# A change to a kernel

A Trainium2 kernel in raw Bass for eight cores. Each change is traced through the code before it is run; then its result is given, and at the end why.

## The inputs

From the reference program:

~~~python
D_MODEL = 1024
BATCH = 1
SEQ = 512
DEPTH = 1
CHUNK = 64
D_MIX = D_MODEL
D_SSM = D_MIX // 2
SSM_GROUP = 16
N_SSM_GROUPS = D_SSM // SSM_GROUP
SSM_STATE = 64
D_CONV = D_MIX - D_SSM
CONV_WIDTH = 31
D_IN_PROJ = D_SSM + 2 * D_CONV
PEER_HEADS = 8
PEER_KEYS = 128
PEER_EXPERTS = PEER_KEYS * PEER_KEYS
PEER_TOPK = 16
PEER_DKEY = 256
PEER_HALF = PEER_DKEY // 2
PEER_BLOCK = 128
EPS = 1e-6
DT_MIN = 0.001
DT_MAX = 0.1
kernel_name = "hybrid_s5_conformer_peer_block"
~~~

The reference program's inputs, by name, type and shape, before any split over the cores:

~~~text
x: float32 [1, 512, 1024]
norm1_g: float32 [1, 1024]
w_in: float32 [1, 1024, 1536]
lam_re: float32 [1, 32, 64]
lam_im: float32 [1, 32, 64]
log_dt: float32 [1, 32]
ssm_b_re: float32 [1, 32, 64, 16]
ssm_b_im: float32 [1, 32, 64, 16]
ssm_c_re: float32 [1, 32, 16, 64]
ssm_c_im: float32 [1, 32, 16, 64]
ssm_d: float32 [1, 512]
glu_w: float32 [1, 32, 16, 16]
glu_b: float32 [1, 512]
conv_w: float32 [1, 31, 512]
conv_b: float32 [1, 512]
conv_ln_g: float32 [1, 512]
conv_ln_b: float32 [1, 512]
w_out: float32 [1, 1024, 1024]
norm2_g: float32 [1, 1024]
peer_wq: float32 [1, 1024, 2048]
peer_k1: float32 [1, 128, 128]
peer_k2: float32 [1, 128, 128]
peer_u: float32 [1, 16384, 1024]
peer_v: float32 [1, 16384, 1024]
final_g: float32 [1024]
~~~

## The kernel

This version passes the check below. Parts that the changes do not touch are left out, as marked.

~~~python
from contextlib import ExitStack
import numpy as np
import concourse.bass as bass
from concourse import mybir
F32 = mybir.dt.float32
F32R = mybir.dt.float32r
U32 = mybir.dt.uint32
ALU = mybir.AluOpType
ACT = mybir.ActivationFunctionType
AX_X = mybir.AxisListType.X
CORES = 8
P = 128
D = 1024
T = 512
OWN = T // CORES
NC = D // P
BANK = 512
GROUPS, CH, STATE = 32, 16, 64
PAIRS = GROUPS // 2
D_SSM = GROUPS * CH
SUB = P // CH
NSUB = T // SUB
OWN_SUB = OWN // SUB
PAST = NSUB - OWN_SUB
RUN = 8
RUNS = PAST // RUN
REV, FWD, NEAR, FAR = slice(0, SUB), slice(SUB, 2 * SUB), slice(2 * SUB, 2 * SUB + RUN), slice(
    2 * SUB + RUN, 2 * SUB + RUN + RUNS)
NK = 2 * SUB + RUN + RUNS
HALF_SUB = SUB // 2
D_CONV = D - D_SSM
CT = D_CONV // P
WIDTH = 31
XC = 96
C0 = XC - OWN - (WIDTH - 1)
HALO = XC - OWN
H_OWN, H_ALL = D_CONV // 2, D_CONV // 2 + D_CONV // 4
HEADS, KEYS, TOPK = 8, 128, 16
HP = HEADS // 2
EXPERTS = KEYS * KEYS
EPS = 1e-6
NEG = -3.0e38
U_SLOTS, V_SLOTS = 10, 11
BATCH = 4
V_LAG = 2 * BATCH + 1
ROUTE_AFTER = 1
BATCHES = HP * TOPK // BATCH
PER_HP = TOPK // BATCH
LHS_SLOTS = 4
HALF = PAIRS // 2
V_G1, V_G2, V_LG, V_LB, V_CB, V_GB = 0, 8, 16, 20, 24, 28
V_CW = 32
V_D = V_CW + CT * WIDTH
NV = V_D + CT
S_LR, S_LI, S_DT, S_BR, S_BI = (PAIRS * i for i in (0, 1, 2, 3, 3 + CH))
NS = S_BI + PAIRS * CH
PW = 2 * CH
QUADS = P // PW
TWO_PI = (6.28125, 0.0019350051879882812, 3.019916050e-07)
PER_TURN = 0.15915494309189535
MAGIC = 12582912.0
TURN = 6.283185
HOLDS = 4
REG_C = 21600
SUM_AT = 3
SUMS_AT = (3, 4, 5)
LAGS_FIRST = 2
TABLES_AFTER = {1: (4, 5), 2: (6, 7)}
LN_AFTER = 1
CONV_ORDER = (2, 0, 1, 3)
class Chain:
    def __init__(self, eng, sem):
        self.eng, self.sem, self.n = eng, sem, 0
    def step(self, ins):
        ins.then_inc(self.sem, 1)
        self.n += 1
        self.eng.wait_ge(self.sem, self.n)
def gather_order():
    n = HP * TOPK
    order = [("u", i) for i in range(V_LAG)]
    for i in range(V_LAG, n):
        order += [("u", i), ("v", i - V_LAG)]
    return order + [("v", i) for i in range(n - V_LAG, n)]
def build(nc, vecs, ssm, wdiag_d, cblk_d, bt_d, xw_d, xc_d, xr_d, winu_d, winc_d, wout_d, wq_d, bd_d, keys_d, g2_d, gf_d, u_tab, v_tab,
          out_d):
    with ExitStack() as ctx:
        def sb(name, shape, dt=F32):
            return ctx.enter_context(nc.sbuf_tensor(name, shape, dt))
        def sem(name):
            return ctx.enter_context(nc.semaphore(name))
        def sems(text):
            return map(sem, text.split())
        vec = sb("vec", [P, NV])
        ident = sb("ident", [P, P])
        mean_w = sb("mean_w", [P, P])
# ... lines 96 to 104 left out
        xn = sb("xn", [P, D])
        hc = sb("hc", [P, CT, XC])
        cv = sb("cv", [P, CT, OWN])
        cv_sq = sb("cv_sq", [P, CT, OWN])
        ln_std = sb("ln_std", [P, OWN])
# ... lines 110 to 123 left out
        yc = sb("yc", [P, CT, OWN])
        reg_a = sb("reg_a", [P, 4 * 4096])
        xw = reg_a[:, 0:4096].rearrange("p (k t) -> p k t", k=NC)
        winu = reg_a[:, 4096:8192].rearrange("p (k n) -> p k n", k=NC)
        winc = reg_a[:, 8192:16384].rearrange("p (h k n) -> p h k n", h=2, k=NC)
        xg = reg_a[:, 12288:16384].rearrange("p (k t) -> p k t", k=NC)
        u_sb = reg_a[:, 0:2048].rearrange("p (g j h) -> p g j h", g=GROUPS, j=4)
        u_sub = reg_a[:, 2048:4096].rearrange("p (g c) -> p g c", g=GROUPS)
        u_nat = reg_a[:, 4096:6144].rearrange("p (j n) -> p j n", j=4)
        sq_part = reg_a[:, 4096:4096 + T]
        z_prod = reg_a[:, 6144:6144 + 4 * HALF * PAST].rearrange("p (i a c) -> p i a c", i=4, a=HALF)
        reg_b = sb("reg_b", [P, 8192])
        sq = reg_b[:, 0:4096].rearrange("p (k t) -> p k t", k=NC)
# ... lines 137 to 152 left out
        topi = sb("topi", [P, 2, TOPK], U32)
        seli = sb("seli", [P, TOPK], U32)
        pos_u = sb("pos_u", [P, 2, TOPK], U32)
        TAB = PAIRS * NK
        reg_c = sb("reg_c", [P, REG_C])
        at = 0
        def cut(n):
            nonlocal at
            at += n
            return reg_c[:, at - n:at]
        m1_flat = cut(2 * PAIRS * P)
        m1 = m1_flat.rearrange("p (r a m) -> p r a m", r=2, a=PAIRS)
        ab_prod = m1_flat[:, PAIRS * P:].rearrange("p (a k h) -> p a k h", a=PAIRS, k=SUB)
        prm = cut(NS)
        c_flat = cut(2 * PAIRS * PW)
        c_in = c_flat.rearrange("p (r a m) -> p r a m", r=2, a=PAIRS)
        kd = c_flat.rearrange("p (n m) -> p n m", m=PW)
        masked = cut(2 * PAIRS * PW)
        kt = masked.rearrange("p (n e h) -> p n e h", e=2, h=CH)
        phase, half_sin = (masked[:, i * TAB:(i + 1) * TAB].rearrange("p (a k) -> p a k", a=PAIRS) for i in range(2))
        yT, y_sig, ys = (masked[:, i * CT * OWN:(i + 1) * CT * OWN].rearrange("p (a t) -> p a t", a=CT) for i in range(3))
        mag, cos, sin, pr, pi = (cut(TAB).rearrange("p (a k) -> p a k", a=PAIRS) for _ in range(5))
        neg_pi, decay, d_r, d_i, w_r, w_i, q_0, q_1 = (
            cut(PAIRS * SUB).rearrange("p (a k) -> p a k", a=PAIRS) for _ in range(8))
        small = cut(18 * PAIRS).rearrange("p (i a) -> p i a", i=18)
        ab_flat = cut(2 * PAIRS * P)
        ab_r, ab_i = (ab_flat[:, i * PAIRS * P:(i + 1) * PAIRS * P].rearrange("p (a j h) -> p a j h", a=PAIRS, j=SUB)
                      for i in range(2))
        own_s = [ab_flat[:, i * PAIRS * OWN:(i + 1) * PAIRS * OWN].rearrange("p (a t) -> p a t", a=PAIRS)
                 for i in range(4)]
        c_eff = cut(2 * PAIRS * PW).rearrange("p (r a m) -> p r a m", r=2, a=PAIRS)
        kernel_flat = cut(CT * SUB * P)
        kernels = kernel_flat.rearrange("p (n m) -> p n m", m=P)
        uT, u_skip = (cut(CT * OWN).rearrange("p (a t) -> p a t", a=CT) for _ in range(2))
        s_run, s_far = (cut(4 * HALF * RUNS).rearrange("p (i a q) -> p i a q", i=4, a=HALF) for _ in range(2))
        s_red = cut(4 * HALF).rearrange("p (i a) -> p i a", i=4)
        own_part = cut(2 * P).rearrange("p (i t) -> p i t", i=2)
        cprod = [reg_a[:, o:o + OWN * WIDTH].rearrange("p (t k) -> p t k", t=OWN) for o in (6144, 0, 2048, 4096)]
        wq = [reg[:, o:o + 4096].rearrange("p (k n) -> p k n", k=NC)
              for reg, o in ((reg_c, 0), (reg_a, 12288), (reg_a, 0), (reg_a, 8192))]
        uring = reg_c[:, 0:U_SLOTS * 1024].rearrange("p (s n) -> p s n", s=U_SLOTS)
        vring = reg_c[:, U_SLOTS * 1024:(U_SLOTS + V_SLOTS) * 1024].rearrange("p (s n) -> p s n", s=V_SLOTS)
        PS = ctx.enter_context(nc.psum_tensor("PS", [P, 8, BANK], F32))
        vec_in, prm_in, xc_in, misc_in, gb_in = sems("vec_in prm_in xc_in misc_in gb_in")
        chunk_in = [sem(f"chunk_in{k}") for k in range(NC)]
        w0_in = sem("w0_in")
        xg_done, ssum_done, xd_done, ftot_done = sems("xg_done ssum_done xd_done ftot_done")
        winc_in = [sem(f"winc_in{k}") for k in range(2)]
        wout_in = [sem(f"wout_in{k}") for k in range(2)]
        wq0_in = [sem(f"wq0_in{k}") for k in range(2)]
        wq_in = [sem(f"wq_in{k}") for k in range(HP)]
        const_ok, dve_chain, pool_chain = sems("const_ok dve_chain pool_chain")
        sq_done, sq_added, sq_out, own_sq_out, ms_done, std_done, rstd_done = sems(
            "sq_done sq_added sq_out own_sq_out ms_done std_done rstd_done")
        cb_in, warm_zero, kernels_zero = sems("cb_in warm_zero kernels_zero")
        dt_done, exps_done, mag_done, angle_done, trig_done = sems("dt_done exps_done mag_done angle_done trig_done")
        abr_done, abi_done, ceff_done, mask_done = sems("abr_done abi_done ceff_done mask_done")
        u_done, u_out, nat_out, uto_done, uto_out, skip_done = sems(
            "u_done u_out nat_out uto_done uto_out skip_done")
        m1_part, m1_out, ut_done, us_out_act, us_out_dve, z_done, z_read, s_ready, e_done = sems(
            "m1_part m1_out ut_done us_out_act us_out_dve z_done z_read s_ready e_done")
        kt_done, kt_out, kd_done, kernels_out = sems("kt_done kt_out kd_done kernels_out")
        y_done, y_out, gate_done, gsig_done, ys_done = sems("y_done y_out gate_done gsig_done ys_done")
        xcs_done, xcsq_done, v_done, g_done, gs_done, h_done, ht_done, hc_done = sems(
            "xcs_done xcsq_done v_done g_done gs_done h_done ht_done hc_done")
        cv_done, mean_done, cen_done, cvsq_done, var_done, lnstd_done, hn_done, yc_done = sems(
            "cv_done mean_done cen_done cvsq_done var_done lnstd_done hn_done yc_done")
        wo_done, x2_done, ss2_done, std2_done, rstd2_done, x2t_done, x2t_out, xn_done = sems(
            "wo_done x2_done ss2_done std2_done rstd2_done x2t_done x2t_out xn_done")
        q_done, q_out, qt_done, qt_out, s_done, s_used, top_done, eid_done, negmax_done, exp_done = sems(
            "q_done q_out qt_done qt_out s_done s_used top_done eid_done negmax_done exp_done")
        dots_done, gelu_done, lhs_done, v_used, u_used, peer_done, fin_done, fss_done, fstd_done, y_ready = sems(
            "dots_done gelu_done lhs_done v_used u_used peer_done fin_done fss_done fstd_done y_ready")
        out_stored = sem("out_stored")
        cprod_done, cprod_act, cprod_dve, fgain_done, frstd_done = sems(
            "cprod_done cprod_act cprod_dve fgain_done frstd_done")
        u_full = [sem(f"u_full{s}") for s in range(U_SLOTS)]
        v_full = [sem(f"v_full{s}") for s in range(V_SLOTS)]
        block = ctx.enter_context(nc.Block())
        order = gather_order()
        def taps_of(a):
            own = hc[:, a, C0:C0 + OWN]
            w = vec[:, V_CW + a * WIDTH:V_CW + (a + 1) * WIDTH].rearrange("p (o k) -> p o k", o=1)
            return (bass.AP(tensor=own.tensor, offset=own.offset, ap=[*own.ap, [1, WIDTH]]),
                    w.broadcast_to([P, OWN, WIDTH]))
        def outer(k, c0):
            n = k.shape[-1]
            return (k.rearrange("p a (k o) -> p a k o", o=1).broadcast_to([P, PAIRS, n, CH]),
                    prm[:, c0:c0 + PAIRS * CH].rearrange("p (a o h) -> p a o h", a=PAIRS, o=1).broadcast_to(
                        [P, PAIRS, n, CH]))
        @block.sync
        def _(sp):
            for k in range(NC):
                if k == 0:
                    sp.dma_start(vec[:], vecs).then_inc(vec_in, 16)
                sp.dma_start(xw[:, k, :], xw_d[:, k, :]).then_inc(chunk_in[k], 16)
                sp.dma_start(winu[:, k, :], winu_d[:, k, :]).then_inc(chunk_in[k] if k else w0_in, 16)
                if k == 0:
                    sp.dma_start(prm, ssm).then_inc(prm_in, 16)
            sp.dma_start(xc, xc_d).then_inc(xc_in, 16)
            sp.dma_start(c_in, cblk_d).then_inc(cb_in, 16)
            sp.dma_start(winc[:, 0], winc_d[:, 0]).then_inc(winc_in[0], 16)
            sp.dma_start(bd[:], bd_d).then_inc(misc_in, 16)
            sp.dma_start(keyT[:], keys_d).then_inc(misc_in, 16)
            for h in range(2):
                sp.dma_start(xr[h * OWN:(h + 1) * OWN, :], xr_d[h * OWN:(h + 1) * OWN, h * BANK:(h + 1) * BANK]
                             ).then_inc(misc_in, 16)
            sp.wait_ge(sq_added, 2)
            sp.dma_start(wout[:, 0:CT, :], wout_d[:, 0:CT, :]).then_inc(wout_in[0], 16)
            sp.wait_ge(u_done, 4)
            sp.dma_start(winc[:, 1], winc_d[:, 1]).then_inc(winc_in[1], 16)
            sp.wait_ge(z_done, 2)
            for i in range(2):
                half = slice(i * CT, (i + 1) * CT)
                sp.dma_start(wq[0][:, half], wq_d[0][:, half]).then_inc(wq0_in[i], 16)
            sp.wait_ge(g_done, 1)
            sp.dma_start(wq[3], wq_d[3]).then_inc(wq_in[3], 16)
            sp.wait_ge(ht_done, 1)
            sp.dma_start(wout[:, CT:NC, :], wout_d[:, CT:NC, :]).then_inc(wout_in[1], 16)
            sp.wait_ge(v_done, 1)
            sp.dma_start(wq[1], wq_d[1]).then_inc(wq_in[1], 16)
            sp.wait_ge(cv_done, CT)
            sp.dma_start(wq[2], wq_d[2]).then_inc(wq_in[2], 16)
            sp.wait_ge(wo_done, 1)
            sp.dma_start(g2b, g2_d).then_inc(gb_in, 16)
            for h in range(2):
                sp.dma_start(gfb[h * OWN:(h + 1) * OWN, :], gf_d[h * OWN:(h + 1) * OWN, h * BANK:(h + 1) * BANK]
                             ).then_inc(gb_in, 16)
            sp.wait_ge(y_ready, 1)
            sp.dma_start(out_d[:, 0:BANK], y_out_sb[0:OWN, :]).then_inc(out_stored, 16)
            sp.wait_ge(out_stored, 32)
        @block.gpsimd
        def _(pool):
            for table, each in ((kk, (1, 1)), (kf, (SUB, SUB * RUN))):
                for part, base, step in ((REV, SUB - 1, -1), (FWD, 1, 1), (NEAR, 0, each[0]), (FAR, 0, each[1])):
                    pool.iota(table[:, part], [[step, part.stop - part.start]], base=base, channel_multiplier=0,
                              allow_small_or_imprecise_dtypes=True).then_inc(pool_chain, 1)
            pool.iota(pid[:], [[0, 1]], base=0, channel_multiplier=1).then_inc(pool_chain, 1)
            pool.memset(ident[:], 0.0).then_inc(pool_chain, 1)
            pool.memset(dup_eye[:], 0.0).then_inc(pool_chain, 1)
            pool.memset(ones[:], 1.0).then_inc(const_ok, 1)
            pool.memset(epsc[:], EPS).then_inc(const_ok, 1)
            pool.memset(nth[:], 1.0 / 32).then_inc(const_ok, 1)
            pool.memset(mean_w[:], 1.0 / D_CONV).then_inc(const_ok, 1)
            pool.iota(iota16[:], [[1, TOPK]], base=0, channel_multiplier=0,
                      allow_small_or_imprecise_dtypes=True).then_inc(const_ok, 1)
            pool.wait_ge(pool_chain, 11)
            pool.affine_select(out=ident[:], in_=ident[:], compare_op=ALU.not_equal, fill=1.0, base=0,
                               pattern=[[-1, P]], channel_multiplier=1).then_inc(const_ok, 1)
            for n, base in enumerate((0, -OWN, OWN)):
                if n:
                    pool.wait_ge(pool_chain, 11 + n)
                pool.affine_select(out=dup_eye[:], in_=dup_eye[:], compare_op=ALU.not_equal, fill=1.0, base=base,
                                   pattern=[[-1, P]], channel_multiplier=1).then_inc(const_ok if n == 2 else pool_chain, 1)
            tt = pool.tensor_tensor
            pool.memset(kernel_flat, 0.0).then_inc(kernels_zero, 1)
            pool.wait_ge(hc_done, 2)
            pool.wait_ge(cprod_dve, 2)
            tt(cprod[3], *taps_of(3), ALU.mult).then_inc(cprod_done, 1)
            n_u = n_v = 0
            pool.wait_ge(y_done, 1)
            for kind, n in order:
                hp, k = divmod(n, TOPK)
                if kind == "u":
                    if k % 8 == 0:
                        pool.wait_ge(eid_done, n // 8 + 1)
                    s = n_u % U_SLOTS
                    if n_u >= U_SLOTS:
                        pool.wait_ge(u_used, n_u - U_SLOTS + 1)
                    pool.indirect_dma_start(uring[:, s, :], None, u_tab, bass.IndirectOffsetOnAxis(
                        ap=eid[:, hp, k:k + 1], axis=0)).then_inc(u_full[s], 16)
                    n_u += 1
                else:
                    s = n_v % V_SLOTS
                    if n_v >= V_SLOTS:
                        pool.wait_ge(v_used, n_v - V_SLOTS + 1)
                    pool.indirect_dma_start(vring[:, s, :], None, v_tab, bass.IndirectOffsetOnAxis(
                        ap=eid[:, hp, k:k + 1], axis=0)).then_inc(v_full[s], 16)
                    n_v += 1
        @block.scalar
        def _(act):
            act.wait_ge(warm_zero, 1)
            act.activation(warm[:], warm[:], ACT.Exp)
            act.wait_ge(vec_in, 16)
            def window_chunk(k):
                act.wait_ge(chunk_in[k], 32 if k else 16)
                act.activation(xg[:, k, :], xw[:, k, :], ACT.Copy, scale=vec[:, V_G1 + k:V_G1 + k + 1]
                               ).then_inc(xg_done, 1)
                act.activation(sq[:, k, :], xw[:, k, :], ACT.Square).then_inc(sq_done, 1)
            window_chunk(0)
            act.wait_ge(prm_in, 16)
            act.activation(small[:, 0, :], prm[:, S_DT:S_DT + PAIRS], ACT.Exp).then_inc(dt_done, 1)
            window_chunk(1)
            act.wait_ge(exps_done, 1)
            act.activation(mag, mag, ACT.Exp).then_inc(mag_done, 1)
# ... lines 348 to 368 left out
            def input_table(n):
                act.wait_ge(m1_part, n + 1)
                act.activation(m1[:, n // 4, (n % 4) * 4:(n % 4) * 4 + 4, :].rearrange("p a m -> p (a m)"),
                               PS[:, (5, 7)[n % 2], :], ACT.Copy).then_inc(m1_out, 1)
            def u_rows(j):
                act.wait_ge(u_done, j + 1)
                act.activation(u_sb[:, :, j, :], PS[:, j, :].rearrange("p (g h) -> p g h", g=GROUPS), ACT.Copy,
                               scale=rstd[:, j:j + 1]).then_inc(u_out, 1)
                act.activation(u_nat[:, j, :], PS[:, j, :], ACT.Copy, scale=rstd[:, j:j + 1]).then_inc(nat_out, 1)
# ... lines 378 to 390 left out
            for b in (0, 2):
                act.wait_ge(ut_done, b + 1)
                act.activation(u_sub[:, b * SUB:(b + 1) * SUB, :].rearrange("p g c -> p (g c)"), PS[:, b, :], ACT.Copy
                               ).then_inc(us_out_act, 1)
            act.wait_ge(kernels_zero, 1)
            act.wait_ge(kd_done, 1)
            for q in range(QUADS):
# ... lines 398 to 406 left out
            for a in range(CT):
                act.activation(u_skip[:, a], uT[:, a], ACT.Copy, scale=vec[:, V_D + a:V_D + a + 1]).then_inc(skip_done, 1)
            act.wait_ge(g_done, 1)
            for i, cols in enumerate((slice(0, H_OWN), slice(H_OWN, H_ALL))):
                act.activation(g_sig[:, cols], PS[:, 4, cols], ACT.Sigmoid, scale=rstd[:, T // P + i:T // P + i + 1]
                               ).then_inc(gs_done, 1)
            act.wait_ge(ht_done, 1)
            act.activation(hc[:].rearrange("p (e b) t -> p e b t", e=2)[:, :, :, HALO:XC],
                           PS[:, 7, 0:2 * P].rearrange("p (b e t) -> p e b t", b=2, e=2), ACT.Copy).then_inc(hc_done, 1)
            act.activation(hc[:, :, 0:HALO], PS[:, 7, 2 * P:3 * P].rearrange("p (a t) -> p a t", a=CT), ACT.Copy
                           ).then_inc(hc_done, 1)
            act.wait_ge(hc_done, 2)
            for k in range(WIDTH):
                ins = act.activation(cprod[1][:, :, k], hc[:, 1, C0 + k:C0 + k + OWN], ACT.Copy,
                                     scale=vec[:, V_CW + WIDTH + k:V_CW + WIDTH + k + 1])
            ins.then_inc(cprod_act, 1)
            act.wait_ge(y_done, 1)
            act.activation(yT.rearrange("p a t -> p (a t)"), PS[:, 6, 0:CT * OWN], ACT.Gelu).then_inc(y_out, 1)
            act.wait_ge(gate_done, CT)
            for a in range(CT):
                act.activation(y_sig[:, a, :], PS[:, 3, a * OWN:(a + 1) * OWN], ACT.Sigmoid,
                               bias=vec[:, V_GB + a:V_GB + a + 1]).then_inc(gsig_done, 1)
            act.activation(warm[:], epsc[:], ACT.Sqrt)
            act.wait_ge(cen_done, 1)
            act.activation(cv_sq[:], cv[:], ACT.Square).then_inc(cvsq_done, 1)
            act.wait_ge(var_done, 1)
            act.activation(ln_std[:], PS[:, 7, OWN:2 * OWN], ACT.Sqrt, bias=epsc[:]).then_inc(lnstd_done, 1)
            act.wait_ge(hn_done, 1)
            for a in range(CT):
                act.activation(yc[:, a], cv[:, a, :], ACT.Silu, bias=vec[:, V_LB + a:V_LB + a + 1],
                               scale=vec[:, V_LG + a:V_LG + a + 1]).then_inc(yc_done, 1)
            act.activation(warm[:], epsc[:], ACT.Sqrt)
            act.wait_ge(x2_done, 1)
# ... lines 440 to 443 left out
            def query(hp):
                act.wait_ge(q_done, hp + 1)
                act.activation(q_sb[:], PS[:, hp % 2, 0:2 * P], ACT.Copy, scale=ss2[:, 2:3]).then_inc(q_out, 1)
                act.wait_ge(qt_done, hp + 1)
                act.activation(qT[:].rearrange("p i n -> p (i n)"), PS[:, 2, 0:2 * P], ACT.Copy).then_inc(qt_out, 1)
            def exps(hp):
                act.wait_ge(negmax_done, hp + 1)
                act.activation(gates[:, hp, :], selv[:, hp, :], ACT.Exp, bias=gstat[:, hp, 0:1]).then_inc(exp_done, 1)
# ... lines 452 to 470 left out
        def _(pe):
            def square_sums(half):
                pe.wait_ge(const_ok, 7)
                for q in range(4):
                    k = half * 4 + q
                    pe.wait_ge(sq_done, k + 1)
                    mm = pe.matmul(PS[q * 32:(q + 1) * 32, 7, :], ones[:], sq[:, k, :], start=(half == 0),
                                   stop=(half == 1))
                mm.then_inc(sq_added, 1)
            def own_square_sums():
                pe.wait_ge(xcsq_done, 1)
                for k in range(NC):
                    q = k % 4
                    mm = pe.matmul(PS[q * 32:(q + 1) * 32, 6, 0:XC], ones[:], xc_sq[:, k, :], start=(k < 4),
                                   stop=(k >= 4))
                mm.then_inc(own_sq_out, 1)
            def mean_squares():
                pe.wait_ge(sq_out, 3)
                for j in range(T // P):
                    pe.matmul(PS[:, 4, j:j + 1], sq_part[:, j * P:(j + 1) * P], nth[:], start=True, stop=True)
                for i in range(2):
                    j = T // P + i
                    mm = pe.matmul(PS[:, 4, j:j + 1], own_part[:, i], nth[:], start=True, stop=True)
                mm.then_inc(ms_done, 1)
            def input_table(n):
                bank = PS[:, (5, 7)[n % 2], :]
                if n >= 2:
                    pe.wait_ge(m1_out, n - 1)
                else:
                    pe.wait_ge(sq_out, 1)
                pe.wait_ge((abr_done, abi_done)[n // 4], 1)
                for a in range(4):
                    src = (ab_r, ab_i)[n // 4][:, (n % 4) * 4 + a].rearrange("p j h -> p (j h)")
                    mm = pe.transpose(bank[:, a * P:(a + 1) * P], src, ident[:])
                mm.then_inc(m1_part, 1)
            def u_product(k, j):
                return pe.matmul(PS[:, j, :], xg[:, k, j * P:(j + 1) * P], winu[:, k, :], start=(k == 0),
                                 stop=(k == NC - 1))
# ... lines 509 to 532 left out
            def sub_inputs(b):
                pe.wait_ge(u_out, 4)
                pe.wait_ge(nat_out, b + 1)
                for g in range(b * SUB, (b + 1) * SUB):
                    for j2 in range(2):
                        rows = slice(j2 * 64, (j2 + 1) * 64)
                        mm = pe.matmul(PS[rows, b, (g % SUB) * NSUB:(g % SUB + 1) * NSUB],
                                       u_sb[rows, g].rearrange("p j h -> p (j h)"), ident[rows, rows], start=True,
                                       stop=True)
                mm.then_inc(ut_done, 1)
            def sub_states(half):
                pe.wait_ge(us_out_act, half + 1)
                pe.wait_ge(us_out_dve, half + 1)
                pe.wait_ge(m1_out, 8)
                for ri in range(2):
                    for g in range(half * GROUPS // 2, (half + 1) * GROUPS // 2):
                        a, rows = g // 2, slice((g % 2) * STATE, (g % 2 + 1) * STATE)
                        mm = pe.matmul(PS[rows, 2 * half + ri, (a % HALF) * NSUB:(a % HALF + 1) * NSUB],
                                       m1[:, ri, a, rows], u_sub[:, g, :], start=True, stop=True)
                mm.then_inc(z_done, 1)
            def y_part(a):
                return PS[a % 4 * PW:(a % 4 + 1) * PW, 6, (a // 4) * OWN:(a // 4 + 1) * OWN]
            def own_kernels():
                pe.wait_ge(ceff_done, 1)
                pe.wait_ge(m1_out, 7)
                for a in range(PAIRS):
                    for ri, ab in enumerate((ab_r, ab_i)):
                        mm = pe.matmul(PS[a % 4 * PW:(a % 4 + 1) * PW, 5, (a // 4) * P:(a // 4 + 1) * P],
                                       c_eff[:, ri, a, :], ab[:, a].rearrange("p j h -> p (j h)"), start=(ri == 0),
                                       stop=(ri == 1), skip_group_check=True)
                mm.then_inc(kt_done, 1)
            def own_inputs():
                for j in range(HALF_SUB):
                    for a in range(CT):
                        for j2 in range(2):
                            rows = slice(j2 * 64 + 32, j2 * 64 + 64)
                            mm = pe.transpose(PS[:, (4, 7)[j2], (j * CT + a) * 32:(j * CT + a + 1) * 32],
                                              u_nat[rows, j, a * P:(a + 1) * P], ident[rows, rows])
                mm.then_inc(uto_done, 1)
# ... lines 572 to 585 left out
                    for q in range(4):
                        mm = pe.matmul(bank[q * HALO:(q + 1) * HALO, H_OWN:H_ALL], xc[:, k, 0:HALO],
                                       winc[:, half, k, q * P:(q + 1) * P], **flags[k])
                mm.then_inc((g_done, v_done)[half], 1)
            def skip_term():
                pe.wait_ge(kernels_out, QUADS)
                pe.wait_ge(skip_done, CT)
                pe.matmul(PS[:, 6, 0:CT * OWN], ident[:], u_skip.rearrange("p a t -> p (a t)"), start=True, stop=False,
                          skip_group_check=True)
            def own_block(lags):
                for lag in lags:
                    for a in range(CT):
                        pe.matmul(PS[:, 6, a * OWN:(a + 1) * OWN].rearrange("p (c j) -> p c j", j=SUB)[:, :, lag:SUB],
                                  kernels[:, a * SUB + SUB - 1 - lag, :],
                                  uT[:, a, :].rearrange("p (c j) -> p c j", j=SUB)[:, :, 0:SUB - lag], start=False,
                                  stop=False, skip_group_check=True)
            def state_outputs(half):
                pe.wait_ge(e_done, half + 1)
                for a in range(half * HALF, (half + 1) * HALF):
                    for i in range(4):
                        mm = pe.matmul(y_part(a), c_eff[:, i // 2, a, :], own_s[i][:, a, :], start=False,
                                       stop=(half == 1 and i == 3), skip_group_check=True)
                return mm
            own_kernels()
            for b in range(4):
                sub_inputs(b)
            sub_states(0)
            sub_states(1)
            own_inputs()
            conv_product(0)
            conv_product(1)
            skip_term()
            own_block(range(LAGS_FIRST))
            pe.wait_ge(h_done, 2)
            for b in range(2):
                pe.transpose(PS[:, 7, b * P:(b + 1) * P], h_sb[:, b * P:(b + 1) * P], ident[:])
            pe.transpose(PS[:, 7, 2 * P:3 * P], h_sb[:, H_OWN:H_ALL], ident[:]).then_inc(ht_done, 1)
            own_block(range(LAGS_FIRST, SUB))
            state_outputs(0)
            state_outputs(1).then_inc(y_done, 1)
            def keep_clock(n):
                for _ in range(n):
                    pe.matmul(PS[:, 5, 0:2 * KEYS], ident[:], keyT[:].rearrange("p i n -> p (i n)"), start=True,
                              stop=True)
            pe.wait_ge(misc_in, 64)
            pe.wait_ge(y_out, 1)
            pe.wait_ge(z_read, 3)
            for a in range(CT):
                pe.matmul(PS[:, 3, a * OWN:(a + 1) * OWN], bd[:, a, :], yT[:, a, :], start=True, stop=True
                          ).then_inc(gate_done, 1)
            pe.wait_ge(h_done, 2)
            keep_clock(HOLDS)
            def project(lhs, w, start=False, stop=False):
                for h in range(2):
                    mm = pe.matmul(PS[h * OWN:(h + 1) * OWN, 4, :], lhs, w[:, h * BANK:(h + 1) * BANK], start=start,
                                   stop=stop)
                return mm
            def mean_of(x, col, tiles, done=None):
                for i, a in enumerate(tiles):
                    if done is None:
                        pe.wait_ge(cv_done, i + 1)
                    mm = pe.matmul(PS[:, 7, col:col + OWN], mean_w[:], x[:, a, :], start=(i == 0), stop=(i == CT - 1))
                mm.then_inc(done or mean_done, 1)
            mean_of(cv, 0, CONV_ORDER)
            pe.wait_ge(ys_done, 1)
            pe.wait_ge(wout_in[0], 16)
            for a in range(CT):
                project(ys[:, a], wout[:, a], start=(a == 0))
                if a == LN_AFTER:
                    pe.wait_ge(cvsq_done, 1)
                    mean_of(cv_sq, OWN, range(CT), var_done)
            pe.wait_ge(wout_in[1], 16)
            for a in range(CT):
                pe.wait_ge(yc_done, a + 1)
                mm = project(yc[:, a], wout[:, CT + a], stop=(a == CT - 1))
# ... lines 661 to 665 left out
            def queries(hp):
                if hp > 0:
                    pe.wait_ge(wq_in[hp], 16)
                if hp >= 2:
                    pe.wait_ge(q_out, hp - 1)
                for k in range(NC):
# ... lines 672 to 674 left out
                    for e in range(2):
                        mm = pe.matmul(PS[e * OWN:(e + 1) * OWN, hp % 2, 0:2 * P], x2T[:, k, :],
                                       wq[hp][:, k, e * 2 * P:(e + 1) * 2 * P], start=(k == 0), stop=(k == NC - 1))
                    if hp == 0 and k == SUM_AT:
                        pe.wait_ge(ss2_done, 1)
                        pe.matmul(PS[:, 5, 0:1], dup_eye[:], ss2[:, 0:1], start=True, stop=True).then_inc(ssum_done, 1)
                mm.then_inc(q_done, 1)
            def scores(hp):
                pe.wait_ge(q_out, hp + 1)
                for i in range(2):
                    mm = pe.transpose(PS[:, 2, i * P:(i + 1) * P], q_sb[:, i * P:(i + 1) * P], ident[:])
                mm.then_inc(qt_done, 1)
                pe.wait_ge(qt_out, hp + 1)
                if hp >= 2:
                    pe.wait_ge(s_used, hp - 1)
                for i in range(2):
                    mm = pe.matmul(PS[:, (3, 7)[hp % 2], i * P:(i + 1) * P], qT[:, i, :], keyT[:, i, :], start=True,
                                   stop=True)
                mm.then_inc(s_done, 1)
            def both_heads():
                pe.wait_ge(std2_done, 1)
                for h in range(2):
                    rows = slice(h * OWN, (h + 1) * OWN)
                    mm = pe.matmul(PS[:, 5 + h, :], dup_eye[rows, :], xr[rows, :], start=True, stop=True)
                mm.then_inc(xd_done, 1)
# ... lines 700 to 716 left out
        def _(dve):
            ch = Chain(dve, dve_chain)
            step = ch.step
            tt, ts, stt = dve.tensor_tensor, dve.tensor_scalar, dve.scalar_tensor_tensor
            dt, lrdt, lidt, den, fr, fi, t1, t2, nr, t3, t4, nfr, nfi, f1, f8, f64, tn = (
                small[:, i, :] for i in range(17))
            lr, li = prm[:, S_LR:S_LR + PAIRS], prm[:, S_LI:S_LI + PAIRS]
            def per_k(x, n):
                return x.rearrange("p (a k) -> p a k", k=1).broadcast_to([P, PAIRS, n])
            def each(k):
                return k.rearrange("p (o k) -> p o k", o=1).broadcast_to([P, PAIRS, k.shape[-1]])
            dve.memset(warm[:], 0.0).then_inc(warm_zero, 1)
            dve.wait_ge(prm_in, 16)
            dve.wait_ge(dt_done, 1)
# ... lines 731 to 733 left out
            tt(mag, per_k(lrdt, NK), each(kf[:]), ALU.mult).then_inc(exps_done, 1)
            step(ts(tn, lidt, PER_TURN, MAGIC, ALU.mult, ALU.add))
            step(ts(tn, tn, -MAGIC, None, ALU.add))
            step(stt(t1, tn, -TWO_PI[0], lidt, ALU.mult, ALU.add))
            step(stt(t2, tn, -TWO_PI[1], t1, ALU.mult, ALU.add))
            step(stt(t1, tn, -TWO_PI[2], t2, ALU.mult, ALU.add))
            step(ts(f1, t1, PER_TURN, None, ALU.mult))
            for small_f, large_f in ((f1, f8), (f8, f64)):
                step(ts(tn, small_f, float(SUB), MAGIC, ALU.mult, ALU.add))
                step(ts(tn, tn, -MAGIC, None, ALU.add))
                step(stt(large_f, small_f, float(SUB), tn, ALU.mult, ALU.subtract))
            own_k = slice(REV.start, FWD.stop)
            tt(phase[:, :, own_k], per_k(f1, 2 * SUB), each(kk[:, own_k]), ALU.mult)
            tt(phase[:, :, NEAR], per_k(f8, RUN), each(kk[:, NEAR]), ALU.mult)
            step(tt(phase[:, :, FAR], per_k(f64, RUNS), each(kk[:, FAR]), ALU.mult))
            step(ts(cos, phase, MAGIC, None, ALU.add))
            step(ts(cos, cos, -MAGIC, None, ALU.add))
            tt(phase, phase, cos, ALU.subtract).then_inc(angle_done, 1)
            dve.wait_ge(mag_done, 1)
            dve.wait_ge(trig_done, 2)
            step(tt(cos, half_sin, half_sin, ALU.mult))
            step(ts(cos, cos, -2.0, 1.0, ALU.mult, ALU.add))
            tt(pr, mag, cos, ALU.mult)
            step(tt(pi, mag, sin, ALU.mult))
# ... lines 758 to 766 left out
            a_r, a_i = (x[:, :, FWD.start] for x in (pr, pi))
            ts(nr, a_r, -1.0, None, ALU.add)
            tt(t1, lr, lr, ALU.mult)
            step(tt(t2, li, li, ALU.mult))
# ... lines 771 to 779 left out
            step(tt(fi, fi, den, ALU.mult))
            ts(nfr, fr, -1.0, None, ALU.mult)
            step(ts(nfi, fi, -1.0, None, ALU.mult))
            dve.wait_ge(xcsq_done, 1)
            dve.wait_ge(vec_in, 16)
            tt(xc, xc, vec[:, V_G1:V_G1 + NC].rearrange("p (k o) -> p k o", o=1).broadcast_to([P, NC, XC]), ALU.mult
               ).then_inc(xcs_done, 1)
            def per_m(x):
                return x.rearrange("p (a m) -> p a m", m=1).broadcast_to([P, PAIRS, PW])
            dve.wait_ge(cb_in, 16)
            tt(c_eff[:, 0], c_in[:, 0], per_m(fr), ALU.mult)
            step(tt(c_eff[:, 1], c_in[:, 1], per_m(fi), ALU.mult))
# ... lines 792 to 794 left out
            tt(c_eff[:, 1], c_eff[:, 1], c_in[:, 1], ALU.add).then_inc(ceff_done, 1)
            step(ts(pid[:], pid[:], 4, None, ALU.logical_shift_right))
            step(ts(pid[:], pid[:], 1, None, ALU.bitwise_and))
            step(dve.tensor_copy(mask[:, 1:2], pid[:]))
            ts(mask[:, 0:1], mask[:, 1:2], -1.0, 1.0, ALU.mult, ALU.add).then_inc(mask_done, 1)
            ts(neg_pi, pi[:, :, FWD], -1.0, None, ALU.mult)
            step(dve.tensor_copy(decay, mag[:, :, NEAR.start + 1:NEAR.start + 2].broadcast_to([P, PAIRS, SUB])))
            step(dve.memset(decay[:, :, 0:1], 0.0))
            dve.wait_ge(kt_out, 2)
            dve.transpose(kd.rearrange("p n m -> p (n m)"), masked).then_inc(kd_done, 1)
            for b in (1, 3):
                dve.wait_ge(ut_done, b + 1)
                dve.tensor_copy(u_sub[:, b * SUB:(b + 1) * SUB, :].rearrange("p g c -> p (g c)"), PS[:, b, :]
                                ).then_inc(us_out_dve, 1)
            def z_of(half, ri):
                return PS[:, 2 * half + ri, :].rearrange("p (a c) -> p a c", a=HALF)
# ... lines 811 to 833 left out
            def block_states():
                later = slice(1, SUB)
                c_n, s_n = (x[:, :, NEAR] for x in (cos, sin))
                banked = lambda x: x.rearrange("p (b a) k -> p b a k", b=2)[:, :, :, later]
# ... lines 838 to 841 left out
                tt(banked(d_i), z_i, banked(c_n), ALU.mult)
                tt(banked(q_1), z_r, banked(s_n), ALU.mult).then_inc(z_read, 1)
                dve.wait_ge(z_read, 3)
                tt(d_r[:, :, later], d_r[:, :, later], q_0[:, :, later], ALU.add)
                step(tt(d_i[:, :, later], d_i[:, :, later], q_1[:, :, later], ALU.subtract))
                flat = lambda x: x.rearrange("p a k -> p (a k)")
                dve.tensor_tensor_scan(flat(w_r), flat(decay), flat(d_r), 0.0, ALU.mult, ALU.add)
                step(dve.tensor_tensor_scan(flat(w_i), flat(decay), flat(d_i), 0.0, ALU.mult, ALU.add))
                tt(d_r, w_r, c_n, ALU.mult)
                tt(q_0, w_i, s_n, ALU.mult)
                tt(d_i, w_r, s_n, ALU.mult)
                step(tt(q_1, w_i, c_n, ALU.mult))
                tt(d_r, d_r, q_0, ALU.subtract)
                step(tt(d_i, d_i, q_1, ALU.add))
            def own_states(half):
                mine = slice(half * HALF, (half + 1) * HALF)
                dve.wait_ge(kt_done, 1)
                s_r, s_i = (x[:, mine].rearrange("p a (c o) -> p a c o", o=1).broadcast_to([P, HALF, OWN_SUB, SUB])
                            for x in (d_r, d_i))
                a_r, a_i, n_i = (x.rearrange("p a (o j) -> p a o j", o=1).broadcast_to([P, HALF, OWN_SUB, SUB])
                                 for x in (pr[:, mine, FWD], pi[:, mine, FWD], neg_pi[:, mine]))
                for i, (s, power) in enumerate(((s_r, a_r), (s_i, n_i), (s_r, a_i), (s_i, a_r))):
                    ins = tt(own_s[i][:, mine].rearrange("p a (c j) -> p a c j", j=SUB), s, power, ALU.mult)
                ins.then_inc(e_done, 1)
            past_state(0)
            past_state(1)
            block_states()
            dve.wait_ge(rstd_done, 1)
            dve.wait_ge(v_done, 1)
            for i, cols in enumerate((slice(0, H_OWN), slice(H_OWN, H_ALL))):
                dve.wait_ge(gs_done, i + 1)
                stt(h_sb[:, cols], PS[:, 5, cols], rstd[:, T // P + i:T // P + i + 1], g_sig[:, cols], ALU.mult,
                    ALU.mult).then_inc(h_done, 1)
            own_states(0)
            dve.wait_ge(hc_done, 2)
            tt(cprod[2], *taps_of(2), ALU.mult).then_inc(cprod_dve, 1)
            own_states(1)
            tt(cprod[0], *taps_of(0), ALU.mult).then_inc(cprod_dve, 1)
            def tap_sums(a):
                step(dve.tensor_reduce(cv[:, a, :], cprod[a], AX_X, ALU.add))
                ts(cv[:, a, :], cv[:, a, :], vec[:, V_CB + a:V_CB + a + 1], None, ALU.add).then_inc(cv_done, 1)
            dve.wait_ge(cprod_dve, 2)
            tap_sums(2)
            tap_sums(0)
            dve.wait_ge(cprod_act, 1)
            tap_sums(1)
            dve.wait_ge(cprod_done, 1)
            tap_sums(3)
            dve.wait_ge(gsig_done, CT)
            dve.wait_ge(y_out, 1)
            tt(ys, yT, y_sig, ALU.mult).then_inc(ys_done, 1)
            def per_a(x):
                return x.rearrange("p (o t) -> p o t", o=1).broadcast_to([P, CT, OWN])
            dve.wait_ge(mean_done, 1)
            tt(cv[:], cv[:], per_a(PS[:, 7, 0:OWN]), ALU.subtract).then_inc(cen_done, 1)
            dve.wait_ge(lnstd_done, 1)
            step(dve.reciprocal(ln_std[:], ln_std[:]))
            dve.wait_ge(cvsq_done, 1)
            dve.wait_ge(cen_done, 1)
            tt(cv[:], cv[:], per_a(ln_std[:]), ALU.mult).then_inc(hn_done, 1)
            dve.wait_ge(misc_in, 64)
            dve.wait_ge(wo_done, 1)
            tt(xr[:], PS[:, 4, :], xr[:], ALU.add).then_inc(x2_done, 1)
            dve.wait_ge(x2t_done, 1)
            for h in range(2):
                mine = slice(h * CT, (h + 1) * CT)
                tt(x2T[:, mine], PS[:, 6, :].rearrange("p (j h t) -> p h j t", j=CT, h=2)[:, h],
                   vec[:, V_G2 + h * CT:V_G2 + (h + 1) * CT].rearrange("p (j o) -> p j o", o=1).broadcast_to([P, CT, OWN]),
                   ALU.mult).then_inc(x2t_out, 1)
            dve.wait_ge(std2_done, 1)
            dve.reciprocal(ss2[:, 2:3], ss2[:, 1:2]).then_inc(rstd2_done, 1)
            n_top = 0
            def stage(ins):
                nonlocal n_top
                n_top += 1
                ins.then_inc(top_done, 1)
                dve.wait_ge(top_done, n_top)
            def top8(n, values, index, src, cut):
                part = slice(8 * n, 8 * n + 8)
                rows = range(len(src))
                for j in rows:
                    ins = dve.max(values[j][:, part], src[j])
                stage(ins)
                for j in rows:
                    ins = dve.max_index(index[j][:, part], values[j][:, part], src[j])
                    if n == 0:
                        ins = dve.match_replace(cut[j], values[j][:, part], src[j], NEG)
                stage(ins)
            def experts(hp, n):
                part = slice(8 * n, 8 * n + 8)
                ts(pos_u[:, 0, part], seli[:, part], 4, None, ALU.logical_shift_right)
                stage(ts(pos_u[:, 1, part], seli[:, part], TOPK - 1, None, ALU.bitwise_and))
                stage(dve.tensor_copy(pos_f[:, :, part], pos_u[:, :, part]))
                eq8 = eq[:, :, part]
# ... lines 936 to 943 left out
            def route(hp):
# ... lines 945 to 948 left out
                top8(0, *lists, src, rest)
                top8(1, *lists, rest, None)
                dve.sem_inc(s_used, 1)
                dve.tensor_copy(topf, topi[:])
# ... lines 953 to 956 left out
                experts(hp, 0)
                ts(gstat[:, hp, 0:1], selv[:, hp, 0:1], -1.0, None, ALU.mult)
                top8(1, [selv[:, hp]], [seli[:]], [cand_cut], None)
                dve.sem_inc(negmax_done, 1)
                experts(hp, 1)
            n_u = 0
            def dot(hp, k):
                nonlocal n_u
                s = n_u % U_SLOTS
                dve.wait_ge(u_full[s], 16 * (n_u // U_SLOTS + 1))
                ins = stt(uring[:, s, :], uring[:, s, :], 1.0, xn[:], ALU.mult, ALU.mult, accum_out=dots[:, hp, k:k + 1])
                ins.then_inc(u_used, 1)
                n_u += 1
            def normalise(hp):
                dve.wait_ge(exp_done, hp + 1)
                step(dve.tensor_reduce(gstat[:, hp, 1:2], gates[:, hp, :], AX_X, ALU.add))
                step(dve.reciprocal(gstat[:, hp, 2:3], gstat[:, hp, 1:2]))
            def weights(b):
                hp, i = divmod(b, PER_HP)
                part = slice(i * BATCH, (i + 1) * BATCH)
                dve.wait_ge(gelu_done, b + 1)
                step(stt(gates[:, hp, part], gates[:, hp, part], gstat[:, hp, 2:3], gact[:, hp, part], ALU.mult,
                         ALU.mult))
                if b >= LHS_SLOTS:
                    dve.wait_ge(v_used, (b - LHS_SLOTS + 1) * BATCH)
                tt(v_lhs[:, b % LHS_SLOTS], pair_eye[:].rearrange("p (o t) -> p o t", o=1).broadcast_to([P, BATCH, OWN]),
                   gates[:, hp, part].rearrange("p (k o) -> p k o", o=1).broadcast_to([P, BATCH, OWN]), ALU.mult
                   ).then_inc(lhs_done, 1)
# ... lines 985 to 1009 left out
            dve.wait_ge(fgain_done, 1)
            ts(y_out_sb, junk, ss2[:, 2:3], None, ALU.mult).then_inc(y_ready, 1)
def kernel(**inputs):
    import concourse.bacc as bacc
# ... lines 1014 to 1016 left out
    def channels(v):
        return v.reshape(-1, P).T
    def chunks(w):
        return w.reshape(-1, P, w.shape[-1]).transpose(1, 0, 2)
    def states(v):
        return v.reshape(PAIRS, 2, STATE, -1).transpose(1, 2, 0, 3).reshape(P, -1)
    def pair_blocks(v):
        out = np.zeros((2, STATE, PAIRS, 2, CH), np.float32)
        for e in range(2):
            out[e, :, :, e] = v.reshape(PAIRS, 2, CH, STATE)[:, e].transpose(2, 0, 1)
        return out.reshape(P, PAIRS, PW)
    def input_blocks(v):
        out = np.zeros((PAIRS, 2, CH, 2, STATE), np.float32)
        for e in range(2):
            out[:, e, :, e] = v.reshape(PAIRS, 2, STATE, CH)[:, e].transpose(0, 2, 1)
        return out.reshape(CT, P, P).transpose(1, 0, 2)
    taps = np.zeros((P, WIDTH, P), np.float32)
    taps[range(P), :, range(P)] = layer["conv_w"].T[:P]
    cw = layer["conv_w"].T.reshape(CT, P, WIDTH).transpose(1, 0, 2).reshape(P, -1)
    vecs = np.concatenate([channels(layer["norm1_g"]), channels(layer["norm2_g"]), channels(layer["conv_ln_g"]),
                           channels(layer["conv_ln_b"]), channels(layer["conv_b"]),
                           channels(layer["glu_b"]), cw, channels(layer["ssm_d"])], axis=1)
    log_dt = np.broadcast_to(layer["log_dt"][:, None], (GROUPS, STATE))
    ssm = np.concatenate([states(layer["lam_re"]), states(layer["lam_im"]), states(log_dt),
                          states(layer["ssm_b_re"]), states(layer["ssm_b_im"])], axis=1)
# ... lines 1042 to 1047 left out
    shared = {
        "vecs": vecs, "ssm": ssm,
        "wdiag": taps, "cblk": np.stack([pair_blocks(layer["ssm_c_re"]), pair_blocks(layer["ssm_c_im"])], axis=1),
        "bt": np.stack([input_blocks(layer["ssm_b_re"]), input_blocks(layer["ssm_b_im"])], axis=2),
        "winu": chunks(layer["w_in"][:, :D_SSM]),
        "winc": np.stack([chunks(layer["w_in"][:, D_SSM + D_CONV:]), chunks(layer["w_in"][:, D_SSM:D_SSM + D_CONV])],
                         axis=1),
        "wout": chunks(layer["w_out"]),
        "wq": layer["peer_wq"].reshape(NC, P, HP, 4 * P).transpose(2, 1, 0, 3), "bd": glu_bd, "keys": keys,
        "g2": np.broadcast_to(layer["norm2_g"], (P, D)), "gf": np.broadcast_to(a["final_g"], (P, D)),
        "u_tab": layer["peer_u"], "v_tab": layer["peer_v"],
# ... lines 1059 to 1072 left out
    args = {n.removesuffix("_in"): nc.dram_tensor(n, v.shape, F32, kind="ExternalInput").ap()
            for n, v in in_maps[0].items()}
    out = nc.dram_tensor("out", (OWN, D), F32, kind="ExternalOutput").ap()
    build(nc, args["vecs"], args["ssm"], args["wdiag"], args["cblk"], args["bt"], args["xw"], args["xc"], args["xr"],
          args["winu"], args["winc"], args["wout"], args["wq"], args["bd"], args["keys"], args["g2"], args["gf"], args["u_tab"], args["v_tab"], out)
    result = run_bass_kernel_spmd(nc, in_maps, core_ids=list(range(CORES)))
    return np.concatenate([r["out"] for r in result.results])[None]
~~~

## The check

Each version is built for the chip and then run in the instruction-level simulator with its race detector on. The run must end, and the outputs must be finite and agree with the reference within bounds. A version can fail by a data race, a semaphore race, a deadlock, NaN or inf, wrong values, a read of memory that it has not written, or a refusal by the build. The simulator fills memory that was never written with NaN and refuses most reads of bytes that still belong to an earlier tile.

## Change 1, to the kernel above

~~~diff
--- before.py
+++ after.py
@@ -187,6 +187,7 @@
         s_run, s_far = (cut(4 * HALF * RUNS).rearrange("p (i a q) -> p i a q", i=4, a=HALF) for _ in range(2))
         s_red = cut(4 * HALF).rearrange("p (i a) -> p i a", i=4)
         own_part = cut(2 * P).rearrange("p (i t) -> p i t", i=2)
+        wdiag = reg_a[:, 8192:8192 + WIDTH * P].rearrange("p (k m) -> p k m", k=WIDTH)
         cprod = [reg_a[:, o:o + OWN * WIDTH].rearrange("p (t k) -> p t k", t=OWN) for o in (6144, 0, 2048, 4096)]
         wq = [reg[:, o:o + 4096].rearrange("p (k n) -> p k n", k=NC)
               for reg, o in ((reg_c, 0), (reg_a, 12288), (reg_a, 0), (reg_a, 8192))]
@@ -204,7 +205,7 @@
         const_ok, dve_chain, pool_chain = sems("const_ok dve_chain pool_chain")
         sq_done, sq_added, sq_out, own_sq_out, ms_done, std_done, rstd_done = sems(
             "sq_done sq_added sq_out own_sq_out ms_done std_done rstd_done")
-        cb_in, warm_zero, kernels_zero = sems("cb_in warm_zero kernels_zero")
+        cb_in, warm_zero, kernels_zero, wdiag_in, dconv_done = sems("cb_in warm_zero kernels_zero wdiag_in dconv_done")
         dt_done, exps_done, mag_done, angle_done, trig_done = sems("dt_done exps_done mag_done angle_done trig_done")
         abr_done, abi_done, ceff_done, mask_done = sems("abr_done abi_done ceff_done mask_done")
         u_done, u_out, nat_out, uto_done, uto_out, skip_done = sems(
@@ -266,11 +267,13 @@
                 half = slice(i * CT, (i + 1) * CT)
                 sp.dma_start(wq[0][:, half], wq_d[0][:, half]).then_inc(wq0_in[i], 16)
             sp.wait_ge(g_done, 1)
-            sp.dma_start(wq[3], wq_d[3]).then_inc(wq_in[3], 16)
+            sp.dma_start(wdiag, wdiag_d).then_inc(wdiag_in, 16)
             sp.wait_ge(ht_done, 1)
             sp.dma_start(wout[:, CT:NC, :], wout_d[:, CT:NC, :]).then_inc(wout_in[1], 16)
             sp.wait_ge(v_done, 1)
             sp.dma_start(wq[1], wq_d[1]).then_inc(wq_in[1], 16)
+            sp.wait_ge(dconv_done, 1)
+            sp.dma_start(wq[3], wq_d[3]).then_inc(wq_in[3], 16)
             sp.wait_ge(cv_done, CT)
             sp.dma_start(wq[2], wq_d[2]).then_inc(wq_in[2], 16)
             sp.wait_ge(wo_done, 1)
@@ -307,7 +310,7 @@
             tt = pool.tensor_tensor
             pool.memset(kernel_flat, 0.0).then_inc(kernels_zero, 1)
             pool.wait_ge(hc_done, 2)
-            pool.wait_ge(cprod_dve, 2)
+            pool.wait_ge(cprod_dve, 1)
             tt(cprod[3], *taps_of(3), ALU.mult).then_inc(cprod_done, 1)
             n_u = n_v = 0
             pool.wait_ge(y_done, 1)
@@ -620,7 +623,14 @@
             for b in range(2):
                 pe.transpose(PS[:, 7, b * P:(b + 1) * P], h_sb[:, b * P:(b + 1) * P], ident[:])
             pe.transpose(PS[:, 7, 2 * P:3 * P], h_sb[:, H_OWN:H_ALL], ident[:]).then_inc(ht_done, 1)
-            own_block(range(LAGS_FIRST, SUB))
+            own_block(range(LAGS_FIRST, LAGS_FIRST + 1))
+            pe.wait_ge(wdiag_in, 16)
+            pe.wait_ge(hc_done, 2)
+            for k in range(WIDTH):
+                mm = pe.matmul(PS[:, 4, 0:OWN], wdiag[:, k, :], hc[:, 0, C0 + k:C0 + k + OWN], start=(k == 0),
+                               stop=(k == WIDTH - 1))
+            mm.then_inc(dconv_done, 1)
+            own_block(range(LAGS_FIRST + 1, SUB))
             state_outputs(0)
             state_outputs(1).then_inc(y_done, 1)
             def keep_clock(n):
@@ -876,13 +886,13 @@
             dve.wait_ge(hc_done, 2)
             tt(cprod[2], *taps_of(2), ALU.mult).then_inc(cprod_dve, 1)
             own_states(1)
-            tt(cprod[0], *taps_of(0), ALU.mult).then_inc(cprod_dve, 1)
             def tap_sums(a):
                 step(dve.tensor_reduce(cv[:, a, :], cprod[a], AX_X, ALU.add))
                 ts(cv[:, a, :], cv[:, a, :], vec[:, V_CB + a:V_CB + a + 1], None, ALU.add).then_inc(cv_done, 1)
-            dve.wait_ge(cprod_dve, 2)
+            dve.wait_ge(cprod_dve, 1)
             tap_sums(2)
-            tap_sums(0)
+            dve.wait_ge(dconv_done, 1)
+            ts(cv[:, 0, :], PS[:, 4, 0:OWN], vec[:, V_CB:V_CB + 1], None, ALU.add).then_inc(cv_done, 1)
             dve.wait_ge(cprod_act, 1)
             tap_sums(1)
             dve.wait_ge(cprod_done, 1)
~~~

### Trace

1. The diff, hunk by hunk.
 - A view `wdiag` over `reg_a[:, 8192:12160]` (31*128 = 3968 words), shaped [128, 31, 128].
 - New semaphores `wdiag_in` and `dconv_done`.
 - SP: after `g_done` the load of `wq[3]` becomes the load of `wdiag`; `wq[3]` moves behind `dconv_done >= 1`, after the `wq[1]` load.
 - Pool: the wait before `cprod[3]` falls from `cprod_dve >= 2` to 1.
 - PE: `own_block(range(2, 8))` splits into lag 2 and lags 3 to 7; between them stand waits on `wdiag_in` and `hc_done` and 31 matmuls into `PS[:, 4, 0:64]`, ending in `dconv_done`.
 - DVE: the `cprod[0]` product and `tap_sums(0)` go; `cprod_dve` is awaited at 1; `cv[:, 0, :]` comes from bank 4 plus bias after `dconv_done`.

2. What lives at words 8192 to 12160? `winc` spans 8192:16384 with h=2, so `winc[:, 0]` is 8192:12288 and `winc[:, 1]` starts at 12288. `wq[3]` is also 8192:12288. `z_prod` is 6144 + 4*8*56 = 7936 at most, and `cprod` entries end at 8128. The readers of `winc[:, 0]` are the matmuls of `conv_product(0)`, whose last one carries `g_done`; the printed operand is `winc[:, half, k, ...]`, so half 1 reads only the upper region. The Trainium skill's TensorE page says matmuls complete in program order, so `g_done = 1` covers all these reads. Part of `conv_product` is left out, including any wait on `winc_in[0]`; the printed increment is what SP uses, as the old `wq[3]` load did on the same bytes.

3. Can `wq[3]` overwrite `wdiag` too early? SP runs `wait_ge(dconv_done, 1)` first, and that increment is on the k = 30 matmul. All 31 stationary reads precede it. The `wdiag` load itself has landed because PE waited for `wdiag_in >= 16`, a semaphore with one DMA of 16. The write-after-write pair is thus ordered through PE.

4. Who fills `wdiag`, and with what? The host has `taps = np.zeros((P, WIDTH, P))` with `taps[range(P), :, range(P)] = layer["conv_w"].T[:P]`, so entry [p, k, p] is tap k of channel p. It goes in as `"wdiag": taps`, reaches `build` as `wdiag_d`, shape [128, 31, 128], matching the view. The DMA covers every word read. With out = lhsT.T @ rhs, matmul k gives out[m, t] += w[m, k] * hc[m, 0, C0 + k + t]. C0 = 96 - 64 - 30 = 2: k = 0 reads columns 2 to 65, k = 15 reads 17 to 80, k = 30 reads 32 to 95, inside XC = 96. The removed `taps_of(0)` used the same columns and `cw` chunk 0, which holds the same channels 0 to 127. The bias `vec[:, V_CB:V_CB + 1]` is column a = 0 of the former expression. Values agree up to fp32 summation order.

5. Could zeros times NaN spread? The matmul sums over all 128 partitions. `hc` is fully written by two activations (columns 32 to 95 and 0 to 31 for all four chunks), and PE waits for `hc_done >= 2`, both increments from ACT in its FIFO order. No unwritten word enters, and both operands are F32.

6. Is bank 4 free when the first new matmul writes it? `conv_product(0)` left its gates there, columns 0:384, and ACT reads them in two Sigmoid activations carrying `gs_done`. PE has no direct wait on `gs_done` here. However, PE ran `wait_ge(h_done, 2)` before the transposes; DVE increments `h_done` the second time only after `dve.wait_ge(gs_done, 2)`. The chain ACT read, `gs_done`, DVE, `h_done`, PE closes both the overwrite and a PSUM bank collision. DVE's `h_sb` reads `PS[:, 5, cols]`, another bank.

7. Does the new group disturb an open group? Bank 6 has an accumulation in progress, begun by `skip_term` with start=True. The new start=True on bank 4 clears only bank 4 bits, by the Trainium skill's PSUM page: a zero region is one bank times the written quadrants. k = 0 clears and overwrites columns 0:64, k = 1 to 30 accumulate with M = 128, so all quadrants are covered. The lag split {2} + {3..7} keeps every lag once.

8. Who touches bank 4 next? DVE reads it after `dconv_done >= 1`; PE continues in bank 6, then bank 3 for the gates, bank 5 for `keep_clock`, bank 7 for means. The next printed bank 4 write is `project`, following `mean_of(cv, 0, CONV_ORDER)`, which waits up to `cv_done >= 4`. DVE's read is the second `cv_done` increment, so it is complete. VectorE may take its one tensor input from PSUM, and the output is SBUF, so the operand is legal.

9. Do `cv_done` counts hold? Increments come in DVE order: chunk 2 (1), chunk 0 (2), chunk 1 (3), chunk 3 (4). `CONV_ORDER = (2, 0, 1, 3)` with waits 1, 2, 3, 4 matches; SP's `cv_done >= CT` still reaches 4. The later in-place subtraction on `cv` waits for `mean_done`, which follows all four.

10. Is Pool's earlier start safe? `cprod[3]` occupies 4096 to 6080, formerly `u_nat` (4096:6144). Its last printed readers are the `own_inputs` transposes on PE, before `ht_done`; Pool waits on `hc_done >= 2`, which ACT raises after `ht_done`. The only other nearby user, `z_prod`, begins at 6144. The removed second product wrote 6144 up, so the lost wait guarded no byte here. `cprod_dve` now gets one increment, and the two printed waiters both ask for 1; no printed wait for 2 remains.

11. Can the waits form a cycle? PE at the new block needs `wdiag_in` (SP past `g_done`, raised by an earlier PE matmul) and `hc_done` (ACT past `ht_done`, also earlier). ACT's skip, gate and `hc` steps come before its `y_done` wait. DVE issues `own_states(0)` and `own_states(1)` before waiting on `dconv_done`, needing only `hc_done` in between; so `e_done` reaches 2 for `state_outputs`. SP stalls at `dconv_done` after issuing the second `wout` and `wq[1]`; nothing PE needs before that point is behind it. The order is acyclic.

12. Removed and added neighbours: `tap_sums(2)` reads `cprod[2]` after `cprod_dve >= 1`, its own producer's completion. `cprod[0]` has no reader left. `wq[2]` over 0:4096 still waits for all `cv_done`. Counting the printed declarations gives about 147 semaphores with the two new ones, under the 256 on the core, of which some are reserved. SBUF does not grow, since `wdiag` is a view.

13. Weighing: no fault remains open. The riskiest access is the first diagonal matmul into bank 4, over columns ACT has read; `pe.wait_ge(h_done, 2)`, backed by `dve.wait_ge(gs_done, i + 1)`, orders it. The forecast is that the version passes, with residual risk in the omitted lines.

Verdict before the run: it passes the check (chance of passing: 91 in 100).

### Result

The version passed the check. It also gave the right result on a Trainium2 chip.

## Why change 1 passed

A near version failed with a data race:

~~~text
PsumBankConflict: PSUM bank conflict (core 0): PE WRITE(PS) and the earlier DVE READ(PS) both use PSUM bank 7, partitions 0-31, and nothing orders them: the earlier instruction is DVE instruction #121 and engine PE is only synchronized with DVE instructions through #120.
[cut]
~~~

From that version to this one:

~~~diff
--- before.py
+++ after.py
@@ -628,5 +628,5 @@
             pe.wait_ge(hc_done, 2)
             for k in range(WIDTH):
-                mm = pe.matmul(PS[:, 7, 0:OWN], wdiag[:, k, :], hc[:, 0, C0 + k:C0 + k + OWN], start=(k == 0),
+                mm = pe.matmul(PS[:, 4, 0:OWN], wdiag[:, k, :], hc[:, 0, C0 + k:C0 + k + OWN], start=(k == 0),
                                stop=(k == WIDTH - 1))
             mm.then_inc(dconv_done, 1)
@@ -893,5 +893,5 @@
             tap_sums(2)
             dve.wait_ge(dconv_done, 1)
-            ts(cv[:, 0, :], PS[:, 7, 0:OWN], vec[:, V_CB:V_CB + 1], None, ALU.add).then_inc(cv_done, 1)
+            ts(cv[:, 0, :], PS[:, 4, 0:OWN], vec[:, V_CB:V_CB + 1], None, ALU.add).then_inc(cv_done, 1)
             dve.wait_ge(cprod_act, 1)
             tap_sums(1)
~~~

The change could most easily have broken in the PSUM bank that carries the new sums, `PS[:, 4, 0:OWN]`: ACT reads that bank before, DVE reads it after, and PE writes it again later. The first new matmul is ordered behind ACT's gate reads by `pe.wait_ge(h_done, 2)`, since DVE raises `h_done` only after `dve.wait_ge(gs_done, i + 1)`. The next printed PE write of bank 4 is `project`, which follows `mean_of(cv, 0, CONV_ORDER)`. That function waits up to `cv_done` 4, and DVE's read of the sums carries increment 2.

The near version put the sums in bank 7, where `mean_of` itself writes. Its first matmul needs only `cv_done` 1, from `tap_sums(2)`, while the read of the sums, the very next DVE instruction, raises `cv_done` to 2. That fits the message: PE synchronized through #120, the read at #121. The message does not name the PE instruction, but the printed PE code has no other bank 7 write between the sums and that first mean matmul, and the later mean matmuls of `cv` wait for `cv_done` 2 or more. Moving the sums to bank 4 leaves the same waits sufficient.

The deciding rule is in the message and in the Trainium skill's PSUM page: two engines must not touch one bank and quadrant unordered. The code's `cv_done` counts supply the order. The version also ran correctly on a chip; no chip run of the near version is shown.

The trace in hindsight. Step 8 decided it: the next bank 4 write follows the wait for `cv_done` 4, and DVE's read is increment 2. Step 6 closed the other side with the `gs_done`, `h_done` chain.

Step 10 is false in "The only other nearby user, z_prod, begins at 6144": `winu` (4096:8192) and `sq_part` (4096:4608) also overlap `cprod[3]` at 4096:6080. They are used earlier, before `u_done` and `ms_done`, so the conclusion stands.

Step 2 rested partly on the left-out lines of `conv_product`; step 10 named only printed readers of `u_nat`. The pass shows no conflict in either place. The semaphore count of 147 recounts correctly.

To carry over. When a matmul result is moved to a PSUM bank, find the next matmul that writes that bank and check that its wait covers the reader's own increment; a loop that waits for counts 1, 2, 3, 4 protects its first write only to count 1.
